# A change to a kernel

A Trainium2 kernel in Tile for eight cores. Each change is traced through the code before it is run; then its result is given, and at the end why.

## The inputs

From the reference program:

~~~python
D_MODEL = 1024
BATCH = 1
SEQ = 1024
DEPTH = 1
CHUNK = 64
N_HEADS_SB = 8
HEAD_DIM_SB = 64
D_SB = N_HEADS_SB * HEAD_DIM_SB
N_GROUPS_SGU = 8
GROUP_DIM_SGU = 64
D_SGU = N_GROUPS_SGU * GROUP_DIM_SGU
SGU_CHUNK = 128
Q_BLOCK = 128
EPS = 1e-6
IN_WIDTHS = (D_SB, D_SB, D_SB, D_SB, D_SGU, D_SGU, D_SGU, D_MODEL, D_MODEL)
D_IN = 4 * D_SB + 3 * D_SGU + 2 * D_MODEL
kernel_name = 'stickbreak_sgu_gated_hybrid'
_drawn_inputs = setup_float32
def setup_float32(seed: int = 0) -> dict:
    key = jax.random.key(0)
    ks = jax.random.split(key, 13)
    f32 = jnp.float32
    x = jax.random.normal(ks[0], (BATCH, SEQ, D_MODEL), f32)
    norm_g = 1.0 + 0.1 * jax.random.normal(ks[1], (DEPTH, D_MODEL), f32)
    w_in = jax.random.normal(ks[2], (DEPTH, D_MODEL, D_IN), f32) * D_MODEL ** -0.5
    sgu_ln_g = 1.0 + 0.1 * jax.random.normal(ks[3], (DEPTH, N_GROUPS_SGU, GROUP_DIM_SGU), f32)
    sgu_ln_b = 0.1 * jax.random.normal(ks[4], (DEPTH, N_GROUPS_SGU, GROUP_DIM_SGU), f32)
    w_spatial = jax.random.normal(ks[5], (DEPTH, N_GROUPS_SGU, SGU_CHUNK, SGU_CHUNK), f32) * SGU_CHUNK ** -0.5
    b_spatial = 1.0 + 0.1 * jax.random.normal(ks[6], (DEPTH, N_GROUPS_SGU, SGU_CHUNK), f32)
    w_up_a = jax.random.normal(ks[7], (DEPTH, D_SB, D_MODEL), f32) * D_SB ** -0.5
    w_up_b = jax.random.normal(ks[8], (DEPTH, D_SGU, D_MODEL), f32) * D_SGU ** -0.5
    w_out = jax.random.normal(ks[9], (DEPTH, D_MODEL, D_MODEL), f32) * D_MODEL ** -0.5
    final_norm_g = 1.0 + 0.1 * jax.random.normal(ks[10], (D_MODEL,), f32)
    return {'x': x, 'norm_g': norm_g, 'w_in': w_in, 'sgu_ln_g': sgu_ln_g, 'sgu_ln_b': sgu_ln_b,
            'w_spatial': w_spatial, 'b_spatial': b_spatial, 'w_up_a': w_up_a, 'w_up_b': w_up_b,
            'w_out': w_out, 'final_norm_g': final_norm_g}
def setup_float32(seed=0):
    import zlib
    import numpy as np
    out = dict(_drawn_inputs(seed))
    spreads = {}
    factors = {'sgu_ln_g': 3.47, 'sgu_ln_b': 3.425, 'b_spatial': 2.735}
    for name, (base, spread) in spreads.items():
        noise = np.random.default_rng([zlib.crc32(name.encode()), seed]).standard_normal(out[name].shape)
        drawn = base * np.exp(spread * noise) if base else spread * noise
        out[name] = __import__('jax').numpy.asarray(drawn.astype(out[name].dtype))
    for name, factor in factors.items():
        out[name] = (out[name] * factor).astype(out[name].dtype)
    return out
def setup_inputs():
    return {k: jnp.asarray(v).astype(jnp.bfloat16) for k, v in setup_float32(0).items()}
~~~

## The kernel

This version passes the check below.

~~~python
from concourse import mybir
import concourse.bass as bass
from concourse.libnrt import PhysicalAddress, get_dma_mask_from_physical
from concourse.replica_groups import logical_to_physical_core_id
BF = mybir.dt.bfloat16
F32 = mybir.dt.float32
ACT = mybir.ActivationFunctionType
ALU = mybir.AluOpType
ENG = mybir.EngineType
EPS = 1e-6
def input_shard_spec():
    return {}
def kernel(tc, ins, outs):
    nc = tc.nc
    x, w_in = ins["x"][0], ins["w_in"][0]
    out = outs[0][0]
    mult, add = ALU.mult, ALU.add
    pid = nc.partition_id()
    def after(inst, dep, why):
        tc.add_manual_dep(inst.ins, dep.ins.name, mybir.DependencyInfo(mybir.DependencyClass.Sync, mybir.DependencyReason.DATA), reason=why)
    with (
        tc.sbuf_pool(name="cst", bufs=1) as cst,
        tc.sbuf_pool(name="big", bufs=1) as big,
        tc.sbuf_pool(name="wk", bufs=2) as wk,
        tc.psum_pool(name="psA", bufs=3) as psA,
        tc.psum_pool(name="psG", bufs=1) as psG,
    ):
        hTo = big.tile([128, 2, 4, 128], BF, name="hTo")
        hTall = big.tile([128, 2, 8, 4, 128], BF, name="hTall")
        hTh = [hTall[:, h] for h in range(2)]
        yb = big.tile([128, 8, 64], BF, name="yb")
        yb_r = big.tile([128, 8, 64], BF, name="yb_r")
        ya = [big.tile([128, 4, 64], BF, name=f"ya{c}") for c in range(2)]
        ya_r = [big.tile([64, 8, 64], BF, name=f"ya_r{c}") for c in range(2)]
        fin = [big.tile([128, 512], BF, name=f"fin{c}") for c in range(2)]
        fin_all = hTall[:].rearrange("p h r k o -> p (h r k o)").rearrange("p (s d) -> p s d", s=8)
        with tc.collective(
            replica_groups=[list(range(8))],
            shared_outs=[hTall[:], yb_r[:], ya_r[0][:], ya_r[1][:]],
            sems=7,
        ) as cc, tc.manual_schedule(engines={ENG.PE, ENG.Activation, ENG.DVE, ENG.Pool, ENG.SP}):
            xa = big.tile([128, 1024], BF, name="xa")
            nc.sync.dma_start(out=xa[:], in_=x[bass.ds(pid * 128, 128), :])
            xo = big.tile([128, 1024], BF, name="xo")
            xr = x.rearrange("(m s a) d -> s m a d", m=8, s=8)
            gbc = cst.tile([128, 1024], BF, name="gbc")
            nc.scalar.dma_start(out=gbc[:], in_=ins["norm_g"][0:1, :].to_broadcast([128, 1024]))
            nc.sync.dma_start(out=xo[:], in_=xr[bass.ds(pid, 1)].rearrange("o m a d -> (o m) a d"))
            epst = cst.tile([128, 1], F32, name="epst")
            nc.gpsimd.memset(epst[:], EPS)
            ident = cst.tile([128, 128], BF, name="ident")
            nc.gpsimd.memset(ident[:], 1.0)
            nc.gpsimd.affine_select(out=ident[:], in_=ident[:], compare_op=ALU.is_equal, fill=0.0, base=0, pattern=[[-1, 128]], channel_multiplier=1)
            wg = big.tile([128, 8, 2048], BF, name="wg")
            wg_src = w_in[:, 3584:5632].rearrange("(k p) c -> p k c", p=128)
            for k in range(0, 8, 4):
                nc.sync.dma_start(out=wg[:, k:k + 4, 0:512], in_=wg_src[:, k:k + 4, 0:512])
            wqk = big.tile([128, 8, 2, 64], BF, name="wqk")
            wn = big.tile([128, 8, 5, 64], BF, name="wn")
            def load_seg(eng, dst, seg):
                eng.dma_start(out=dst, in_=w_in[:, bass.ds(pid * 64 + seg * 512, 64)].rearrange("(k p) c -> p k c", p=128))
            load_seg(nc.sync, wqk[:, :, 0, :], 0)
            load_seg(nc.sync, wqk[:, :, 1, :], 1)
            phalf = cst.tile([128, 8], F32, name="phalf")
            nc.gpsimd.memset(phalf[:], -0.5)
            negtri = cst.tile([128, 128], BF, name="negtri")
            nc.gpsimd.memset(negtri[:], -1.0)
            nc.gpsimd.affine_select(out=negtri[:], in_=negtri[:], compare_op=ALU.is_ge, fill=0.0, base=0, pattern=[[-1, 128]], channel_multiplier=1)
            negones = cst.tile([128, 128], BF, name="negones")
            nc.gpsimd.memset(negones[:], -1.0)
            mneg = cst.tile([128, 128], BF, name="mneg")
            nc.gpsimd.memset(mneg[:], 0.0)
            nc.gpsimd.affine_select(out=mneg[:], in_=mneg[:], compare_op=ALU.is_gt, fill=-30000.0, base=0, pattern=[[1, 128]], channel_multiplier=-1)
            m01 = cst.tile([128, 128], BF, name="m01")
            nc.gpsimd.memset(m01[:], 1.0)
            nc.gpsimd.affine_select(out=m01[:], in_=m01[:], compare_op=ALU.is_gt, fill=0.0, base=0, pattern=[[1, 128]], channel_multiplier=-1)
            pairm = cst.tile([128, 128], F32, name="pairm")
            nc.gpsimd.memset(pairm[:], 0.0)
            for base in (0, 64, -64):
                nc.gpsimd.affine_select(out=pairm[:], in_=pairm[:], compare_op=ALU.not_equal, fill=1.0, base=base, pattern=[[-1, 128]], channel_multiplier=1)
            def norm_t(src, dst):
                junk = wk.tile([128, 1024], BF, name="junk")
                ss = wk.tile([128, 1], F32, name="ss")
                rs = wk.tile([128, 1], F32, name="rs")
                nc.scalar.activation(junk[:], src[:], ACT.Square, accum_out=ss[:])
                nc.scalar.activation(ss[:], ss[:], ACT.Sqrt, scale=1.0 / 1024, bias=epst[:])
                xg = wk.tile([128, 1024], BF, name="xg")
                nc.vector.tensor_mul(xg[:], src[:], gbc[:])
                nc.vector.reciprocal(rs[:], ss[:])
                xs = wk.tile([128, 1024], BF, name="xs")
                for h in range(2):
                    nc.vector.tensor_scalar(xs[:, h * 512:(h + 1) * 512], xg[:, h * 512:(h + 1) * 512], rs[:], None, mult)
                for h in range(2):
                    pt = psA.tile([128, 4, 128], BF, name="pt", tag="A")
                    for k in range(4):
                        nc.tensor.transpose(pt[:, k, :], xs[:, (h * 4 + k) * 128:(h * 4 + k + 1) * 128], ident[:])
                    if h == 0:
                        nc.vector.tensor_copy(dst[:, h], pt[:])
                    else:
                        nc.scalar.activation(dst[:, h], pt[:], ACT.Copy)
            hTa = big.tile([128, 2, 4, 128], BF, name="hTa")
            norm_t(xa, hTa)
            ag = []
            for h in range(2):
                cc.remote_dma_broadcast_einops(hTh[h].rearrange("p r k o -> p r (k o)"), hTa[:, h].rearrange("p k o -> p (k o)"), remote_sem=cc.sems[h], repeat="R p f -> S p R f")
                ag.append(cc.triggers[-1])
            norm_t(xo, hTo)
            cc.wait_inc(cc.sems[0], 16, acquire=[hTh[0]])
            cc.wait_inc(cc.sems[1], 16, acquire=[hTh[1]])
            for s in range(5):
                load_seg(nc.gpsimd, wn[:, :, s, :], s + 2)
            lngb = cst.tile([128, 64], BF, name="lngb")
            lnbb = cst.tile([128, 64], BF, name="lnbb")
            wsp = cst.tile([128, 128], BF, name="wsp")
            bsp = cst.tile([128, 1], BF, name="bsp")
            d = nc.sync.dma_start(out=wsp[:], in_=ins["w_spatial"][0, bass.ds(pid, 1)].rearrange("o t s -> (o t) s"))
            after(d, ag[1], "weights behind the gather")
            nc.sync.dma_start(out=lngb[:], in_=ins["sgu_ln_g"][0, bass.ds(pid, 1), :].to_broadcast([128, 64]))
            nc.sync.dma_start(out=lnbb[:], in_=ins["sgu_ln_b"][0, bass.ds(pid, 1), :].to_broadcast([128, 64]))
            nc.sync.dma_start(out=bsp[:], in_=ins["b_spatial"][0, bass.ds(pid, 1)].rearrange("o t -> t o"))
            for q in range(1, 4):
                for k in range(0, 8, 4):
                    nc.sync.dma_start(out=wg[:, k:k + 4, q * 512:(q + 1) * 512], in_=wg_src[:, k:k + 4, q * 512:(q + 1) * 512])
            wub = big.tile([128, 4, 1024], BF, name="wub")
            wua = big.tile([128, 4, 1024], BF, name="wua")
            wo = big.tile([128, 8, 1024], BF, name="wo")
            nc.sync.dma_start(out=wub[:], in_=ins["w_up_b"][0].rearrange("(k p) d -> p k d", p=128))
            nc.sync.dma_start(out=wua[:], in_=ins["w_up_a"][0].rearrange("(k p) d -> p k d", p=128))
            nc.sync.dma_start(out=wo[:], in_=ins["w_out"][0].rearrange("(k p) d -> p k d", p=128))
            xo2 = big.tile([128, 2, 512], BF, name="xo2")
            fg = cst.tile([128, 512], BF, name="fg")
            xc = x.rearrange("(c n s a) (h e) -> c h s n a e", c=2, n=4, s=8, h=2)
            for h in range(2):
                for c in range(2):
                    nc.sync.dma_start(out=xo2[h * 64:(h + 1) * 64, c, :], in_=xc[c, h, bass.ds(pid, 1)].rearrange("o n a e -> (o n) a e"))
                nc.sync.dma_start(out=fg[h * 64:(h + 1) * 64, :], in_=ins["final_norm_g"].rearrange("(h d) -> h d", h=2)[h:h + 1, :].to_broadcast([64, 512]))
            tg = big.tile([128, 16, 128], BF, name="tg")
            graw = big.tile([128, 4, 128], F32, name="graw")
            def gates_mm(q):
                pg = psA.tile([128, 4, 128], F32, name="pg", tag="A")
                for i in range(4):
                    m = q * 4 + i
                    for k in range(8):
                        nc.tensor.matmul(pg[:, i, :], wg[:, k, m * 128:(m + 1) * 128], hTo[:, k // 4, k % 4, :], start=(k == 0), stop=(k == 7))
                return pg
            pg = gates_mm(0)
            nc.vector.tensor_copy(graw[:], pg[:])
            qT = big.tile([64, 1024], BF, name="qT")
            kT = big.tile([64, 1024], BF, name="kT")
            pq = [psA.tile([128, 512], F32, name=f"pq{c}", tag="A") for c in range(2)]
            for h in range(2):
                for c in (1, 0):
                    for k in range(4):
                        rhs = hTh[h][:, c * 4:(c + 1) * 4, k, :]
                        nc.tensor.matmul(pq[c][:], wqk[:, h * 4 + k].rearrange("p a c -> p (a c)"), rhs, start=(h == 0 and k == 0), stop=(h == 1 and k == 3))
            for c in (1, 0):
                cs = slice(c * 512, (c + 1) * 512)
                nc.scalar.activation(qT[:, cs], pq[c][0:64, :], ACT.Copy, scale=0.125)
                nc.vector.tensor_copy(kT[:, cs], pq[c][64:128, :])
            raw = big.tile([128, 8, 5, 64], BF, name="raw")
            def nat_block(b):
                pn = psA.tile([128, 320], F32, name="pn", tag="A")
                for k in range(8):
                    nc.tensor.matmul(pn[:], hTh[k // 4][:, b, k % 4, :], wn[:, k].rearrange("p a c -> p (a c)"), start=(k == 0), stop=(k == 7))
                nc.vector.tensor_copy(raw[:, b].rearrange("p a c -> p (a c)"), pn[:])
            groups = [
                [(1, 4, 0), (1, 5, 512), (1, 7, 896)],
                [(0, 0, 0), (0, 1, 512), (0, 3, 896)],
                [(1, 6, 0), (0, 2, 256)],
                [(1, 0, 0), (1, 1, 512)],
                [(1, 2, 0), (1, 3, 512)],
            ]
            gw = [1024, 1024, 512, 1024, 1024]
            gtag = ["g0", "g1", "g2", "g0", "g1"]
            where = {(c, j): (g, off) for g, gr in enumerate(groups) for c, j, off in gr}
            SP = [big.tile([128, gw[g]], BF, name=f"SP{g}") for g in range(5)]
            W = [big.tile([128, gw[g]], BF, name=f"W{g}") for g in range(5)]
            PS = {}
            def tstart(c, j):
                return max(j * 128, c * 512)
            def cols(t, c, j, b0, b1):
                g, off = where[(c, j)]
                o = off - tstart(c, j)
                return t[g][:, o + b0 * 128:o + b1 * 128]
            def phase1(g):
                ps = psG.tile([128, gw[g]], F32, name=f"ps{g}", tag=gtag[g])
                PS[g] = ps
                for c, j, off in groups[g]:
                    t0, t1 = tstart(c, j), (c + 1) * 512
                    nc.tensor.matmul(ps[:, off:off + t1 - t0], kT[:, j * 128:(j + 1) * 128], qT[:, t0:t1], start=(off % 512 == 0), stop=False, skip_group_check=True)
                nc.scalar.activation(SP[g][:], ps[:], ACT.Softplus)
            def masks(g):
                for c, j, off in groups[g]:
                    if j * 128 >= c * 512:
                        sl = SP[g][:, off:off + 128]
                        nc.vector.tensor_mul(sl, sl, m01[:])
            R = {}
            def rsum(c, j):
                top, lo = c * 4 + 3, max(j + 2, c * 4)
                n = (top + 1 - lo) * 128
                r = big.tile([128, n], BF, name=f"R{c}_{j}")
                s1 = cols(SP, c, j + 1, lo, top + 1)
                if lo == j + 2:
                    nc.vector.tensor_add(r[:, :128], s1[:, :128], cols(SP, c, j + 2, lo, lo + 1))
                    if n > 128:
                        r1, _ = R[(c, j + 1)]
                        nc.vector.tensor_add(r[:, 128:n], s1[:, 128:n], r1[:, :n - 128])
                else:
                    r1, lo1 = R[(c, j + 1)]
                    assert lo1 == lo
                    nc.vector.tensor_add(r[:], s1, r1[:])
                R[(c, j)] = (r, lo)
            def phase2(g):
                ps = PS[g]
                for c, j, off in groups[g]:
                    top = c * 4 + 3
                    t0, t1 = tstart(c, j), (c + 1) * 512
                    n = t1 - t0
                    mm = []
                    if j * 128 >= c * 512:
                        mm.append((off, 128, ident[:], mneg[:]))
                    if j < top:
                        lo = max(j + 1, c * 4)
                        if j + 1 >= c * 4:
                            mm.append((off + (j + 1) * 128 - t0, 128, negones[:], cols(SP, c, j + 1, j + 1, j + 2)))
                            lo = j + 2
                        if lo <= top:
                            r, rlo = R[(c, j)]
                            mm.append((off + lo * 128 - t0, (top + 1 - lo) * 128, negones[:], r[:, (lo - rlo) * 128:(top + 1 - rlo) * 128]))
                    mm.append((off, n, negtri[:], SP[g][:, off:off + n]))
                    for i, (o, m, l, r) in enumerate(mm):
                        nc.tensor.matmul(ps[:, o:o + m], l, r, start=False, stop=(i == len(mm) - 1), skip_group_check=True)
                nc.scalar.activation(W[g][:], ps[:], ACT.Exp)
            sz = big.tile([128, 8, 2, 64], BF, name="sz")
            def av(c):
                po = psA.tile([128, 4, 64], F32, name="po", tag="A")
                for b in range(4):
                    bb = c * 4 + b
                    for j in range(bb + 1):
                        nc.tensor.matmul(po[:, b, :], cols(W, c, j, bb, bb + 1), raw[:, j, 0, :], start=(j == 0), stop=(j == bb))
                nc.vector.tensor_tensor(ya[c][:], po[:], sz[:, c * 4:c * 4 + 4, 0, :], mult)
                cc.remote_dma_broadcast_einops(ya_r[c][:], ya[c][:], remote_sem=cc.sems[2 + c], rearrange="R (S a) n c -> S (n a) R c", sizes={"a": 16})
                cc.wait_inc(cc.sems[2 + c], 16, acquire=[ya_r[c][:]])
            phase1(0)
            phase1(1)
            phase1(2)
            nat_block(0)
            nat_block(1)
            masks(0)
            masks(1)
            masks(2)
            for c in (1, 0):
                rsum(c, c * 4 + 1)
                rsum(c, c * 4)
            nat_block(2)
            nat_block(3)
            phase2(0)
            phase2(1)
            phase2(2)
            nat_block(4)
            nat_block(5)
            rsum(1, 3)
            phase1(3)
            phase1(4)
            nat_block(6)
            nat_block(7)
            rsum(1, 2)
            rsum(1, 1)
            rsum(1, 0)
            gel = big.tile([128, 8, 2, 64], F32, name="gel")
            nc.scalar.activation(gel[:], raw[:, :, 2:4, :], ACT.Gelu_apprx_tanh)
            th = big.tile([128, 8, 2, 64], BF, name="th")
            nc.scalar.activation(th[:], raw[:, :, 1:5:3, :], ACT.Tanh, scale=0.5)
            pg = gates_mm(1)
            phase2(3)
            phase2(4)
            nc.scalar.activation(tg[:, 0:4, :], graw[:], ACT.Tanh, scale=0.5)
            nc.scalar.activation(tg[:, 4:8, :], pg[:], ACT.Tanh, scale=0.5)
            nc.vector.scalar_tensor_tensor(sz[:, :, 0, :], th[:, :, 0, :], 1.0, raw[:, :, 1, :], add, mult)
            av(0)
            st = big.tile([128, 8, 6], F32, name="st")
            for n in range(8):
                nc.vector.bn_stats(st[:, n, :], gel[:, n, 1, :])
            sm = {k: big.tile([128, 8], F32, name=f"sm_{k}") for k in ("mu", "df", "d2", "v", "v2", "v3", "rs", "nm")}
            nc.vector.tensor_add(sm["mu"][:], st[:, :, 1], st[:, :, 4])
            nc.vector.tensor_sub(sm["df"][:], st[:, :, 1], st[:, :, 4])
            nc.vector.tensor_add(sm["v"][:], st[:, :, 2], st[:, :, 5])
            nc.vector.tensor_mul(sm["d2"][:], sm["df"][:], sm["df"][:])
            nc.vector.tensor_scalar(sm["nm"][:], sm["mu"][:], 0.5, None, mult)
            nc.vector.scalar_tensor_tensor(sm["v2"][:], sm["d2"][:], 16.0, sm["v"][:], mult, add)
            nc.vector.tensor_scalar(sm["v3"][:], sm["v2"][:], 1.0 / 64, EPS, mult, add)
            nc.gpsimd.tensor_tensor(sm["rs"][:], sm["v3"][:], phalf[:], ALU.pow)
            nc.vector.scalar_tensor_tensor(sz[:, :, 1, :], th[:, :, 1, :], 1.0, raw[:, :, 4, :], add, mult)
            vn = big.tile([128, 8, 64], F32, name="vn")
            vnb = big.tile([128, 8, 64], BF, name="vnb")
            sh = [128, 8, 64]
            nc.vector.tensor_tensor(vn[:], gel[:, :, 1, :], sm["nm"][:].unsqueeze(2).to_broadcast(sh), ALU.subtract)
            nc.vector.memset(wsp[0:64, 64:128], 0.0)
            bspf = cst.tile([128, 1], F32, name="bspf")
            nc.vector.tensor_copy(bspf[:], bsp[:])
            nc.vector.tensor_tensor(vn[:], vn[:], sm["rs"][:].unsqueeze(2).to_broadcast(sh), mult)
            nc.vector.tensor_tensor(vn[:], vn[:], lngb[:].unsqueeze(1).to_broadcast(sh), mult)
            nc.vector.tensor_tensor(vnb[:], vn[:], lnbb[:].unsqueeze(1).to_broadcast(sh), add)
            wspT = cst.tile([128, 128], BF, name="wspT")
            pw = psA.tile([128, 128], BF, name="pw", tag="A")
            nc.tensor.transpose(pw[:], wsp[:], ident[:])
            nc.vector.tensor_copy(wspT[:], pw[:])
            pg = gates_mm(2)
            nc.scalar.activation(tg[:, 8:12, :], pg[:], ACT.Tanh, scale=0.5)
            av(1)
            pm = psA.tile([128, 8, 64], F32, name="pm", tag="A")
            nc.tensor.matmul(pm[:], wspT[:], vnb[:], start=True, stop=True)
            ybt = big.tile([128, 8, 64], BF, name="ybt")
            nc.vector.scalar_tensor_tensor(ybt[:], pm[:], bspf[:], gel[:, :, 0, :], add, mult)
            nc.vector.tensor_mul(yb[:], ybt[:], sz[:, :, 1, :])
            cc.remote_dma_broadcast_einops(yb_r[:], yb[:], remote_sem=cc.sems[4], rearrange="R (S a) n c -> S (n a) R c", sizes={"a": 16})
            cc.wait_inc(cc.sems[4], 16, acquire=[yb_r[:]])
            pg = gates_mm(3)
            nc.scalar.activation(tg[:, 12:16, :], pg[:], ACT.Tanh, scale=0.5)
            def up_a(c):
                pT2 = psA.tile([128, 4, 64], BF, name="pT2", tag="A")
                for k in range(4):
                    nc.tensor.transpose(pT2[:, k, :], ya_r[c][:].rearrange("p r c -> p (r c)")[:, k * 128:(k + 1) * 128], ident[0:64, 0:64])
                yaT = wk.tile([128, 4, 64], BF, name="yaT")
                nc.vector.tensor_copy(yaT[:], pT2[:])
                pa = psA.tile([128, 8, 64], F32, name="pa", tag="A")
                for m in range(8):
                    for k in range(4):
                        nc.tensor.matmul(pa[:, m, :], wua[:, k, m * 128:(m + 1) * 128], yaT[:, k, :], start=(k == 0), stop=(k == 3))
                mA = wk.tile([128, 8, 64], F32, name="mA")
                nc.vector.scalar_tensor_tensor(mA[:], tg[:, 0:8, c * 64:(c + 1) * 64], 1.0, pa[:], add, mult)
                return mA
            mA0 = up_a(0)
            pT = psA.tile([128, 4, 128], BF, name="pT", tag="A")
            for k in range(4):
                nc.tensor.transpose(pT[:, k, :], yb_r[:].rearrange("p r c -> p (r c)")[:, k * 128:(k + 1) * 128], ident[:])
            ybT = big.tile([128, 4, 128], BF, name="ybT")
            nc.vector.tensor_copy(ybT[:], pT[:])
            mB = big.tile([128, 8, 128], F32, name="mB")
            pb = psG.tile([128, 8, 128], F32, name="pb", tag="g0")
            for m in range(8):
                for k in range(4):
                    nc.tensor.matmul(pb[:, m, :], wub[:, k, m * 128:(m + 1) * 128], ybT[:, k, :], start=(k == 0), stop=(k == 3))
            for hh in range(2):
                hs = slice(hh * 4, hh * 4 + 4)
                nc.vector.scalar_tensor_tensor(mB[:, hs, :], tg[:, 8 + hh * 4:12 + hh * 4, :], 1.0, pb[:, hs, :], add, mult)
            def finish(i, c, mA):
                mT = wk.tile([128, 8, 64], BF, name="mT")
                po2 = psA.tile([128, 512], F32, name="po2", tag="A")
                for hh in range(2):
                    hs = slice(hh * 4, hh * 4 + 4)
                    nc.vector.tensor_add(mT[:, hs, :], mA[:, hs, :], mB[:, hs, c * 64:(c + 1) * 64])
                for k in range(8):
                    for h in range(2):
                        nc.tensor.matmul(po2[h * 64:(h + 1) * 64, :], mT[:, k, :], wo[:, k, h * 512:(h + 1) * 512], start=(k == 0), stop=(k == 7))
                y = wk.tile([128, 512], F32, name="y")
                s2 = wk.tile([128, 1], F32, name="s2")
                r2 = wk.tile([128, 1], F32, name="r2")
                junk2 = wk.tile([128, 512], BF, name="junk2")
                nc.vector.scalar_tensor_tensor(y[:], po2[:], 0.25, xo2[:, c, :], mult, add)
                nc.scalar.activation(junk2[:], y[:], ACT.Square, accum_out=s2[:])
                pss = psA.tile([128, 1], F32, name="pss", tag="A")
                nc.tensor.matmul(pss[:], pairm[:], s2[:], start=True, stop=True)
                nc.scalar.activation(s2[:], pss[:], ACT.Sqrt, scale=1.0 / 1024, bias=epst[:])
                nc.vector.reciprocal(r2[:], s2[:])
                nc.vector.scalar_tensor_tensor(fin[c][:], y[:], r2[:], fg[:], mult, mult)
            finish(0, 0, mA0)
            mA1 = up_a(1)
            finish(1, 1, mA1)
            for arm in tc.SwitchCoreId([ENG.Pool], n=128):
                rank = arm.logical % 8
                first = arm.logical - rank
                phys = [logical_to_physical_core_id(first + r, arm.node_id_4) for r in range(8)]
                masks_in = [get_dma_mask_from_physical(p, phys[0]) for p in phys]
                to = PhysicalAddress.from_phys(phys[0], node_id=arm.node_id_4)
                for c in range(2):
                    for h in range(2):
                        cc.remote_dma(fin_all[c * 64:(c + 1) * 64, rank, h * 512:(h + 1) * 512], fin[c][h * 64:(h + 1) * 64, :], remote_sem=cc.sems[5 + c], pid=to.pnc, routing_id=to.rid, dma_engine_mask=masks_in[rank])
                if rank == 0:
                    for c in range(2):
                        cc.wait_inc(cc.sems[5 + c], 2 * sum(m.bit_count() for m in masks_in), acquire=[fin_all[c * 64:(c + 1) * 64]])
            orow = out.rearrange("(c n s a) d -> c n a s d", c=2, n=4, s=8)
            for c in range(2):
                for n in range(4):
                    o = c * 64 + n * 16
                    (nc.sync, nc.scalar)[n % 2].dma_start(out=orow[c, n], in_=fin_all[o:o + 16])
~~~

## The check

Each version is built for the chip and then run in the instruction-level simulator with its race detector on. The run must end, and the outputs must be finite and agree with the reference within bounds. A version can fail by a data race, a semaphore race, a deadlock, NaN or inf, wrong values, a read of memory that it has not written, or a refusal by the build. The simulator fills memory that was never written with NaN and refuses most reads of bytes that still belong to an earlier tile. Tile gives a tile its slot at its first write; tiles of one tag take their slots in the order in which the code first writes them, while other ready work may be reordered; a deadlock over slots is found when the kernel is built.

## Change 1, to the kernel above

~~~diff
--- before.py
+++ after.py
@@ -16,8 +16,6 @@
     out = outs[0][0]
     mult, add = ALU.mult, ALU.add
     pid = nc.partition_id()
-    def after(inst, dep, why):
-        tc.add_manual_dep(inst.ins, dep.ins.name, mybir.DependencyInfo(mybir.DependencyClass.Sync, mybir.DependencyReason.DATA), reason=why)
     with (
         tc.sbuf_pool(name="cst", bufs=1) as cst,
         tc.sbuf_pool(name="big", bufs=1) as big,
@@ -25,44 +23,46 @@
         tc.psum_pool(name="psA", bufs=3) as psA,
         tc.psum_pool(name="psG", bufs=1) as psG,
     ):
-        hTo = big.tile([128, 2, 4, 128], BF, name="hTo")
-        hTall = big.tile([128, 2, 8, 4, 128], BF, name="hTall")
-        hTh = [hTall[:, h] for h in range(2)]
+        hTo = big.tile([128, 8, 8, 16], BF, name="hTo")
+        hT = big.tile([128, 8, 1024], BF, name="hT")
         yb = big.tile([128, 8, 64], BF, name="yb")
         yb_r = big.tile([128, 8, 64], BF, name="yb_r")
         ya = [big.tile([128, 4, 64], BF, name=f"ya{c}") for c in range(2)]
         ya_r = [big.tile([64, 8, 64], BF, name=f"ya_r{c}") for c in range(2)]
         fin = [big.tile([128, 512], BF, name=f"fin{c}") for c in range(2)]
-        fin_all = hTall[:].rearrange("p h r k o -> p (h r k o)").rearrange("p (s d) -> p s d", s=8)
+        fin_all = hT
         with tc.collective(
             replica_groups=[list(range(8))],
-            shared_outs=[hTall[:], yb_r[:], ya_r[0][:], ya_r[1][:]],
-            sems=7,
+            shared_outs=[hT[:], yb_r[:], ya_r[0][:], ya_r[1][:]],
+            sems=5,
         ) as cc, tc.manual_schedule(engines={ENG.PE, ENG.Activation, ENG.DVE, ENG.Pool, ENG.SP}):
-            xa = big.tile([128, 1024], BF, name="xa")
-            nc.sync.dma_start(out=xa[:], in_=x[bass.ds(pid * 128, 128), :])
-            xo = big.tile([128, 1024], BF, name="xo")
-            xr = x.rearrange("(m s a) d -> s m a d", m=8, s=8)
-            gbc = cst.tile([128, 1024], BF, name="gbc")
-            nc.scalar.dma_start(out=gbc[:], in_=ins["norm_g"][0:1, :].to_broadcast([128, 1024]))
-            nc.sync.dma_start(out=xo[:], in_=xr[bass.ds(pid, 1)].rearrange("o m a d -> (o m) a d"))
-            epst = cst.tile([128, 1], F32, name="epst")
-            nc.gpsimd.memset(epst[:], EPS)
+            xt = big.tile([128, 8, 1024], BF, name="xt")
+            wqk = big.tile([128, 8, 2, 64], BF, name="wqk")
+            wn = big.tile([128, 8, 5, 64], BF, name="wn")
+            def load_seg(eng, dst, seg):
+                return eng.dma_start(out=dst, in_=w_in[:, bass.ds(pid * 64 + seg * 512, 64)].rearrange("(k p) c -> p k c", p=128))
+            for b in range(4):
+                nc.sync.dma_start(out=xt[:, b, :], in_=x[b * 128:(b + 1) * 128, :])
+            ngr = cst.tile([8, 128], BF, name="ngr")
+            nc.scalar.dma_start(out=ngr[:], in_=ins["norm_g"][0].rearrange("(k p) -> k p", p=128))
+            load_seg(nc.sync, wqk[:, :, 0, :], 0)
+            load_seg(nc.sync, wqk[:, :, 1, :], 1)
+            for b in range(4, 8):
+                nc.sync.dma_start(out=xt[:, b, :], in_=x[b * 128:(b + 1) * 128, :])
+            for s in range(5):
+                load_seg(nc.sync, wn[:, :, s, :], s + 2)
+            wg = big.tile([128, 8, 2048], BF, name="wg")
+            wg_src = w_in[:, 3584:5632].rearrange("(k p) c -> p k c", p=128)
             ident = cst.tile([128, 128], BF, name="ident")
             nc.gpsimd.memset(ident[:], 1.0)
             nc.gpsimd.affine_select(out=ident[:], in_=ident[:], compare_op=ALU.is_equal, fill=0.0, base=0, pattern=[[-1, 128]], channel_multiplier=1)
-            wg = big.tile([128, 8, 2048], BF, name="wg")
-            wg_src = w_in[:, 3584:5632].rearrange("(k p) c -> p k c", p=128)
-            for k in range(0, 8, 4):
-                nc.sync.dma_start(out=wg[:, k:k + 4, 0:512], in_=wg_src[:, k:k + 4, 0:512])
-            wqk = big.tile([128, 8, 2, 64], BF, name="wqk")
-            wn = big.tile([128, 8, 5, 64], BF, name="wn")
-            def load_seg(eng, dst, seg):
-                eng.dma_start(out=dst, in_=w_in[:, bass.ds(pid * 64 + seg * 512, 64)].rearrange("(k p) c -> p k c", p=128))
-            load_seg(nc.sync, wqk[:, :, 0, :], 0)
-            load_seg(nc.sync, wqk[:, :, 1, :], 1)
+            epst = cst.tile([128, 1], F32, name="epst")
+            nc.gpsimd.memset(epst[:], EPS)
             phalf = cst.tile([128, 8], F32, name="phalf")
             nc.gpsimd.memset(phalf[:], -0.5)
+            m01 = cst.tile([128, 128], BF, name="m01")
+            nc.gpsimd.memset(m01[:], 1.0)
+            nc.gpsimd.affine_select(out=m01[:], in_=m01[:], compare_op=ALU.is_gt, fill=0.0, base=0, pattern=[[1, 128]], channel_multiplier=-1)
             negtri = cst.tile([128, 128], BF, name="negtri")
             nc.gpsimd.memset(negtri[:], -1.0)
             nc.gpsimd.affine_select(out=negtri[:], in_=negtri[:], compare_op=ALU.is_ge, fill=0.0, base=0, pattern=[[-1, 128]], channel_multiplier=1)
@@ -71,54 +71,65 @@
             mneg = cst.tile([128, 128], BF, name="mneg")
             nc.gpsimd.memset(mneg[:], 0.0)
             nc.gpsimd.affine_select(out=mneg[:], in_=mneg[:], compare_op=ALU.is_gt, fill=-30000.0, base=0, pattern=[[1, 128]], channel_multiplier=-1)
-            m01 = cst.tile([128, 128], BF, name="m01")
-            nc.gpsimd.memset(m01[:], 1.0)
-            nc.gpsimd.affine_select(out=m01[:], in_=m01[:], compare_op=ALU.is_gt, fill=0.0, base=0, pattern=[[1, 128]], channel_multiplier=-1)
             pairm = cst.tile([128, 128], F32, name="pairm")
             nc.gpsimd.memset(pairm[:], 0.0)
             for base in (0, 64, -64):
                 nc.gpsimd.affine_select(out=pairm[:], in_=pairm[:], compare_op=ALU.not_equal, fill=1.0, base=base, pattern=[[-1, 128]], channel_multiplier=1)
-            def norm_t(src, dst):
+            gT = cst.tile([128, 8], BF, name="gT")
+            pg0 = psA.tile([128, 8], BF, name="pg0", tag="A")
+            nc.tensor.transpose(pg0[:], ngr[:], ident[0:8, 0:8])
+            nc.vector.tensor_copy(gT[:], pg0[:])
+            ss = cst.tile([128, 8], F32, name="ss")
+            rs = cst.tile([128, 8], F32, name="rs")
+            rhi = cst.tile([128, 8], BF, name="rhi")
+            rlo = cst.tile([128, 8], BF, name="rlo")
+            rsB = big.tile([128, 1024], F32, name="rsB")
+            qT = big.tile([64, 1024], BF, name="qT")
+            kT = big.tile([64, 1024], BF, name="kT")
+            def x_block(b):
                 junk = wk.tile([128, 1024], BF, name="junk")
-                ss = wk.tile([128, 1], F32, name="ss")
-                rs = wk.tile([128, 1], F32, name="rs")
-                nc.scalar.activation(junk[:], src[:], ACT.Square, accum_out=ss[:])
-                nc.scalar.activation(ss[:], ss[:], ACT.Sqrt, scale=1.0 / 1024, bias=epst[:])
-                xg = wk.tile([128, 1024], BF, name="xg")
-                nc.vector.tensor_mul(xg[:], src[:], gbc[:])
-                nc.vector.reciprocal(rs[:], ss[:])
-                xs = wk.tile([128, 1024], BF, name="xs")
-                for h in range(2):
-                    nc.vector.tensor_scalar(xs[:, h * 512:(h + 1) * 512], xg[:, h * 512:(h + 1) * 512], rs[:], None, mult)
-                for h in range(2):
-                    pt = psA.tile([128, 4, 128], BF, name="pt", tag="A")
-                    for k in range(4):
-                        nc.tensor.transpose(pt[:, k, :], xs[:, (h * 4 + k) * 128:(h * 4 + k + 1) * 128], ident[:])
-                    if h == 0:
-                        nc.vector.tensor_copy(dst[:, h], pt[:])
-                    else:
-                        nc.scalar.activation(dst[:, h], pt[:], ACT.Copy)
-            hTa = big.tile([128, 2, 4, 128], BF, name="hTa")
-            norm_t(xa, hTa)
-            ag = []
-            for h in range(2):
-                cc.remote_dma_broadcast_einops(hTh[h].rearrange("p r k o -> p r (k o)"), hTa[:, h].rearrange("p k o -> p (k o)"), remote_sem=cc.sems[h], repeat="R p f -> S p R f")
-                ag.append(cc.triggers[-1])
-            norm_t(xo, hTo)
-            cc.wait_inc(cc.sems[0], 16, acquire=[hTh[0]])
-            cc.wait_inc(cc.sems[1], 16, acquire=[hTh[1]])
-            for s in range(5):
-                load_seg(nc.gpsimd, wn[:, :, s, :], s + 2)
+                nc.scalar.activation(junk[:], xt[:, b, :], ACT.Square, accum_out=ss[:, b:b + 1])
+                pt = psA.tile([128, 8, 128], BF, name="pt", tag="A")
+                for k in range(8):
+                    nc.tensor.transpose(pt[:, k, :], xt[:, b, k * 128:(k + 1) * 128], ident[:])
+                nc.vector.tensor_tensor(hT[:, :, b * 128:(b + 1) * 128], pt[:], gT[:].unsqueeze(2).to_broadcast([128, 8, 128]), mult)
+            def row_scale(c):
+                b4 = slice(c * 4, c * 4 + 4)
+                nc.scalar.activation(rs[:, b4], ss[:, b4], ACT.Sqrt, scale=1.0 / 1024, bias=epst[:])
+                nc.vector.reciprocal(rs[:, b4], rs[:, b4])
+                nc.vector.tensor_copy(rhi[:, b4], rs[:, b4])
+                nc.vector.tensor_sub(rlo[:, b4], rs[:, b4], rhi[:, b4])
+            def row_bcast(c):
+                pr = psG.tile([128, 512], F32, name="pr", tag="g2")
+                for b in range(4):
+                    bb = c * 4 + b
+                    for i, r in enumerate((rhi, rlo)):
+                        nc.tensor.matmul(pr[:, b * 128:(b + 1) * 128], r[:, bb:bb + 1].to_broadcast([128, 128]), ident[:], start=(i == 0), stop=(i == 1))
+                nc.scalar.activation(rsB[:, c * 512:(c + 1) * 512], pr[:], ACT.Copy)
+            def qk(c):
+                cs = slice(c * 512, (c + 1) * 512)
+                pq = psA.tile([128, 512], F32, name="pq", tag="A")
+                for k in range(8):
+                    nc.tensor.matmul(pq[:], wqk[:, k].rearrange("p a c -> p (a c)"), hT[:, k, cs], start=(k == 0), stop=(k == 7))
+                nc.vector.tensor_tensor(kT[:, cs], pq[64:128, :], rsB[64:128, cs], mult)
+                nc.vector.scalar_tensor_tensor(qT[:, cs], pq[0:64, :], 0.125, rsB[0:64, cs], mult, mult)
+            for b in range(4):
+                x_block(b)
+            row_scale(0)
+            row_bcast(0)
+            qk(0)
+            for b in range(4, 8):
+                x_block(b)
+            row_scale(1)
             lngb = cst.tile([128, 64], BF, name="lngb")
             lnbb = cst.tile([128, 64], BF, name="lnbb")
             wsp = cst.tile([128, 128], BF, name="wsp")
             bsp = cst.tile([128, 1], BF, name="bsp")
-            d = nc.sync.dma_start(out=wsp[:], in_=ins["w_spatial"][0, bass.ds(pid, 1)].rearrange("o t s -> (o t) s"))
-            after(d, ag[1], "weights behind the gather")
+            nc.sync.dma_start(out=wsp[:], in_=ins["w_spatial"][0, bass.ds(pid, 1)].rearrange("o t s -> (o t) s"))
             nc.sync.dma_start(out=lngb[:], in_=ins["sgu_ln_g"][0, bass.ds(pid, 1), :].to_broadcast([128, 64]))
             nc.sync.dma_start(out=lnbb[:], in_=ins["sgu_ln_b"][0, bass.ds(pid, 1), :].to_broadcast([128, 64]))
             nc.sync.dma_start(out=bsp[:], in_=ins["b_spatial"][0, bass.ds(pid, 1)].rearrange("o t -> t o"))
-            for q in range(1, 4):
+            for q in range(4):
                 for k in range(0, 8, 4):
                     nc.sync.dma_start(out=wg[:, k:k + 4, q * 512:(q + 1) * 512], in_=wg_src[:, k:k + 4, q * 512:(q + 1) * 512])
             wub = big.tile([128, 4, 1024], BF, name="wub")
@@ -135,34 +146,19 @@
                     nc.sync.dma_start(out=xo2[h * 64:(h + 1) * 64, c, :], in_=xc[c, h, bass.ds(pid, 1)].rearrange("o n a e -> (o n) a e"))
                 nc.sync.dma_start(out=fg[h * 64:(h + 1) * 64, :], in_=ins["final_norm_g"].rearrange("(h d) -> h d", h=2)[h:h + 1, :].to_broadcast([64, 512]))
             tg = big.tile([128, 16, 128], BF, name="tg")
-            graw = big.tile([128, 4, 128], F32, name="graw")
             def gates_mm(q):
                 pg = psA.tile([128, 4, 128], F32, name="pg", tag="A")
                 for i in range(4):
                     m = q * 4 + i
                     for k in range(8):
-                        nc.tensor.matmul(pg[:, i, :], wg[:, k, m * 128:(m + 1) * 128], hTo[:, k // 4, k % 4, :], start=(k == 0), stop=(k == 7))
+                        nc.tensor.matmul(pg[:, i, :], wg[:, k, m * 128:(m + 1) * 128], hTo[:, k].rearrange("p m a -> p (m a)"), start=(k == 0), stop=(k == 7))
                 return pg
-            pg = gates_mm(0)
-            nc.vector.tensor_copy(graw[:], pg[:])
-            qT = big.tile([64, 1024], BF, name="qT")
-            kT = big.tile([64, 1024], BF, name="kT")
-            pq = [psA.tile([128, 512], F32, name=f"pq{c}", tag="A") for c in range(2)]
-            for h in range(2):
-                for c in (1, 0):
-                    for k in range(4):
-                        rhs = hTh[h][:, c * 4:(c + 1) * 4, k, :]
-                        nc.tensor.matmul(pq[c][:], wqk[:, h * 4 + k].rearrange("p a c -> p (a c)"), rhs, start=(h == 0 and k == 0), stop=(h == 1 and k == 3))
-            for c in (1, 0):
-                cs = slice(c * 512, (c + 1) * 512)
-                nc.scalar.activation(qT[:, cs], pq[c][0:64, :], ACT.Copy, scale=0.125)
-                nc.vector.tensor_copy(kT[:, cs], pq[c][64:128, :])
             raw = big.tile([128, 8, 5, 64], BF, name="raw")
             def nat_block(b):
                 pn = psA.tile([128, 320], F32, name="pn", tag="A")
                 for k in range(8):
-                    nc.tensor.matmul(pn[:], hTh[k // 4][:, b, k % 4, :], wn[:, k].rearrange("p a c -> p (a c)"), start=(k == 0), stop=(k == 7))
-                nc.vector.tensor_copy(raw[:, b].rearrange("p a c -> p (a c)"), pn[:])
+                    nc.tensor.matmul(pn[:], hT[:, k, b * 128:(b + 1) * 128], wn[:, k].rearrange("p a c -> p (a c)"), start=(k == 0), stop=(k == 7))
+                nc.vector.tensor_scalar(raw[:, b].rearrange("p a c -> p (a c)"), pn[:], rs[:, b:b + 1], None, mult)
             groups = [
                 [(1, 4, 0), (1, 5, 512), (1, 7, 896)],
                 [(0, 0, 0), (0, 1, 512), (0, 3, 896)],
@@ -239,29 +235,34 @@
                     for j in range(bb + 1):
                         nc.tensor.matmul(po[:, b, :], cols(W, c, j, bb, bb + 1), raw[:, j, 0, :], start=(j == 0), stop=(j == bb))
                 nc.vector.tensor_tensor(ya[c][:], po[:], sz[:, c * 4:c * 4 + 4, 0, :], mult)
-                cc.remote_dma_broadcast_einops(ya_r[c][:], ya[c][:], remote_sem=cc.sems[2 + c], rearrange="R (S a) n c -> S (n a) R c", sizes={"a": 16})
-                cc.wait_inc(cc.sems[2 + c], 16, acquire=[ya_r[c][:]])
+                cc.remote_dma_broadcast_einops(ya_r[c][:], ya[c][:], remote_sem=cc.sems[c], rearrange="R (S a) n c -> S (n a) R c", sizes={"a": 16})
+                cc.wait_inc(cc.sems[c], 16, acquire=[ya_r[c][:]])
+            phase1(1)
+            row_bcast(1)
+            qk(1)
+            own = bass.ds(pid * 16, 16)
+            nc.gpsimd.tensor_tensor(hTo[:], hT[:].rearrange("p k (m a) -> p k m a", a=128)[:, :, :, own], rsB[:].rearrange("p (m a) -> p m a", a=128)[:, :, own].unsqueeze(1).to_broadcast([128, 8, 8, 16]), mult)
+            masks(1)
+            nat_block(0)
+            phase1(2)
             phase1(0)
-            phase1(1)
-            phase1(2)
-            nat_block(0)
             nat_block(1)
+            masks(2)
+            rsum(0, 1)
+            rsum(0, 0)
             masks(0)
-            masks(1)
-            masks(2)
-            for c in (1, 0):
-                rsum(c, c * 4 + 1)
-                rsum(c, c * 4)
+            rsum(1, 5)
+            rsum(1, 4)
             nat_block(2)
             nat_block(3)
-            phase2(0)
             phase2(1)
             phase2(2)
+            phase2(0)
             nat_block(4)
-            nat_block(5)
             rsum(1, 3)
             phase1(3)
             phase1(4)
+            nat_block(5)
             nat_block(6)
             nat_block(7)
             rsum(1, 2)
@@ -271,11 +272,12 @@
             nc.scalar.activation(gel[:], raw[:, :, 2:4, :], ACT.Gelu_apprx_tanh)
             th = big.tile([128, 8, 2, 64], BF, name="th")
             nc.scalar.activation(th[:], raw[:, :, 1:5:3, :], ACT.Tanh, scale=0.5)
-            pg = gates_mm(1)
+            pg = [gates_mm(0)]
             phase2(3)
             phase2(4)
-            nc.scalar.activation(tg[:, 0:4, :], graw[:], ACT.Tanh, scale=0.5)
-            nc.scalar.activation(tg[:, 4:8, :], pg[:], ACT.Tanh, scale=0.5)
+            pg.append(gates_mm(1))
+            for q in range(2):
+                nc.scalar.activation(tg[:, q * 4:q * 4 + 4, :], pg[q][:], ACT.Tanh, scale=0.5)
             nc.vector.scalar_tensor_tensor(sz[:, :, 0, :], th[:, :, 0, :], 1.0, raw[:, :, 1, :], add, mult)
             av(0)
             st = big.tile([128, 8, 6], F32, name="st")
@@ -313,8 +315,8 @@
             ybt = big.tile([128, 8, 64], BF, name="ybt")
             nc.vector.scalar_tensor_tensor(ybt[:], pm[:], bspf[:], gel[:, :, 0, :], add, mult)
             nc.vector.tensor_mul(yb[:], ybt[:], sz[:, :, 1, :])
-            cc.remote_dma_broadcast_einops(yb_r[:], yb[:], remote_sem=cc.sems[4], rearrange="R (S a) n c -> S (n a) R c", sizes={"a": 16})
-            cc.wait_inc(cc.sems[4], 16, acquire=[yb_r[:]])
+            cc.remote_dma_broadcast_einops(yb_r[:], yb[:], remote_sem=cc.sems[2], rearrange="R (S a) n c -> S (n a) R c", sizes={"a": 16})
+            cc.wait_inc(cc.sems[2], 16, acquire=[yb_r[:]])
             pg = gates_mm(3)
             nc.scalar.activation(tg[:, 12:16, :], pg[:], ACT.Tanh, scale=0.5)
             def up_a(c):
@@ -375,12 +377,12 @@
                 to = PhysicalAddress.from_phys(phys[0], node_id=arm.node_id_4)
                 for c in range(2):
                     for h in range(2):
-                        cc.remote_dma(fin_all[c * 64:(c + 1) * 64, rank, h * 512:(h + 1) * 512], fin[c][h * 64:(h + 1) * 64, :], remote_sem=cc.sems[5 + c], pid=to.pnc, routing_id=to.rid, dma_engine_mask=masks_in[rank])
+                        cc.remote_dma(fin_all[c * 64:(c + 1) * 64, rank, h * 512:(h + 1) * 512], fin[c][h * 64:(h + 1) * 64, :], remote_sem=cc.sems[3 + c], pid=to.pnc, routing_id=to.rid, dma_engine_mask=masks_in[rank])
                 if rank == 0:
                     for c in range(2):
-                        cc.wait_inc(cc.sems[5 + c], 2 * sum(m.bit_count() for m in masks_in), acquire=[fin_all[c * 64:(c + 1) * 64]])
+                        cc.wait_inc(cc.sems[3 + c], 2 * sum(m.bit_count() for m in masks_in), acquire=[fin_all[c * 64:(c + 1) * 64]])
             orow = out.rearrange("(c n s a) d -> c n a s d", c=2, n=4, s=8)
             for c in range(2):
                 for n in range(4):
                     o = c * 64 + n * 16
-                    (nc.sync, nc.scalar)[n % 2].dma_start(out=orow[c, n], in_=fin_all[o:o + 16])
+                    (nc.sync, nc.scalar)[c * (n % 2)].dma_start(out=orow[c, n], in_=fin_all[o:o + 16])
~~~

### Trace

1. The diff in order.
   - `after` is removed; `hTo` becomes [128,8,8,16], `hTall` becomes `hT` [128,8,1024], and `fin_all = hT`.
   - `sems` goes from 7 to 5. `xa`, `xo`, `gbc` and the gather are replaced by loads of all of `x` into `xt`. `wn` loads move from Pool to SP.
   - `m01` is built earlier. `ngr`, `gT`, `ss`, `rs`, `rhi`, `rlo`, `rsB`, `x_block`, `row_scale`, `row_bcast` (PSUM tag g2) and `qk` (tag A) are new.
   - The `wsp` load loses its manual edge; `wg` loads run over `range(4)`; `graw` goes.
   - `gates_mm` and `nat_block` use new layouts, and `raw` is scaled by `rs`.
   - Semaphore indices become 0,1 (ya), 2 (yb), 3,4 (fin). Phases, masks and rsums are reordered; Pool forms `hTo`; two `pg` tiles live together; output DMA queues change.

2. Token layout. The old `xo` row m*16+a was token m*128+pid*16+a. The new read views `hT` as (m a), a=128, sliced by `own = bass.ds(pid * 16, 16)`: for pid=3, m=2, a=5 that is 256+48+5=309, stored at column 2*16+5=37. The old formula gives the same token and column.

3. Normalisation algebra. `x_block` writes x·g transposed, unscaled. In `row_bcast`, stationary `r[:, bb:bb+1].to_broadcast([128, 128])` against `ident` gives out[m,n]=r[n] on every partition, and rhi+rlo recovers nearly all of rs. `qk` multiplies columns by `rsB`; `nat_block` multiplies rows by `rs[:, b:b+1]`, where the partition is the token. Each consumer therefore carries rs exactly once, and q keeps its 0.125. `gT[p,k]` is norm_g[k*128+p], from an [8,128] load transposed with `ident[0:8,0:8]`.

4. Accumulation in `pr`. Four column groups share one bank, each with start at i=0 and stop at i=1. Does the start for b=1 damage b=0? The PSUM page of the Trainium skill says a first matmul clears bits, not data, and group b=0 is already complete. Values stay. Later `phase1(2)` reuses g2: (1,6) starts at offset 0, clearing the bank's bits, and (0,2) at 256 with start False finds clear bits and overwrites.

5. PSUM size. `pt` is 8*128*2=2048 B, one bank; `pr` and `pq` are 2048 B. psA takes three banks, g0 and g1 two each, g2 one: eight in all. The bf16 transposes into `pt` write unit-step runs of 128, and `pg0` an even run of 8, which the paired-word rule permits.

6. Slot order and deadlock. Tag g2: pr(0), pr(1), ps2. ACT order is squares 0–3, sqrt, rsB copy 0, squares 4–7, sqrt, Softplus 1, rsB copy 1. Softplus 1 needs `phase1(1)`, whose operands are kT/qT columns 0–511 from `qk(0)`: group 1 is (0,0),(0,1),(0,3), all inside. DVE reaches `qk(0)` after rhi/rlo(0), and PE has issued `row_bcast(0)` by then. No loop arises. Groups 2 and 0 follow `qk(1)`, so their columns exist.
   Tag g1: ps1 is freed by W[1] before ps4; g0: ps0 by W[0] before ps3. For tag A, `gates_mm(0)` and `gates_mm(1)` hold two slots until the Tanh pair; `po` takes the third, needing an earlier `pn` whose DVE evacuation is queued ahead. Both Tanh reads are independent of `po`, so the next tiles get slots too.

7. Reordered rsums. `rsum(0,1)` reads (0,2) block 3 and (0,3) diagonal; these are SP2 and SP1, and masks 1 and 2 come earlier. `rsum(0,0)` reads (0,1), the masked (0,2) diagonal and R(0,1). `rsum(1,5)` reads (1,6) and (1,7), with `masks(0)` done; `rsum(1,4)` follows. `phase2(1)` uses R(0,0) and R(0,1); `phase2(2)` has (1,6) using only SP(1,7), and (0,2) using SP(0,3). All are written before use.

8. Operand legality. `kT` takes one PSUM input and one SBUF input, both at partition 64, output at 0; the different-quadrant hang in the Vector page needs two SBUF tensor inputs. The Pool multiply reads SBUF only, so PSUM is untouched. Its `rsB` pattern has free dims 8 (step 0), 8, 16: three, within a three-dim form. The `hT` pattern's k and m dims merge (1024=8*128). Can Pool use pid? The earlier kernel issued `load_seg(nc.gpsimd, ...)` with the same pid, which establishes the value on that queue. A register offset on a Pool compute operand is new; offsets are pid*32 B and pid*64 B, element aligned.

9. Space. The big pool adds up to about 175,800 B, cst about 4,000 B, and wk twice about 8,710 B: near 197,200 B, or 192.6 KiB. About 208 KiB is usable on trn2, leaving some 15 KiB.

10. Semaphores. ya uses `cc.sems[0]` and `[1]`, yb `[2]`, fin `[3 + c]`, that is 3 and 4; five exist. Each has one kind of incrementer and one wait: 16 for the broadcasts, `2 * sum(...)` for two sends per core. No index overlaps.

11. The reused `hT` on rank 0. Peers write `fin` into it remotely. The removed gather waits had tied all cores together early; can a peer's `fin` land before core 0 has finished with `hT`? A peer's `fin[0]` needs `mB`, which needs `yb_r`, hence core 0's yb. That yb depends on `pm`, a PE product issued after all `nat_block`, `qk` and gate blocks 0–2, and the TensorE page states that MATMULs complete in program order. The PE readers of `hT` are covered.
    The remaining reader is the Pool multiply. `gates_mm(0)` reads `hTo`, so PE waits for that multiply; it precedes `pm` in PE order. Later gates read `hTo`, not `hT`. DVE's writes of `hT` precede its PE readers. The chain closes for every reader.

12. First remote writes. `ya_r` and `yb_r` are written by nobody locally and are listed in `shared_outs`. How the collective signals entry readiness is not printed. The removed `after` edge only ordered weight loads behind the gather; `wsp` keeps its data dependency to the transpose and memset.

13. Output. `fin_all[o:o + 16]` is [16,8,1024], matching `orow[c, n]` as (a,s,d). `[c * (n % 2)]` picks SP for c=0 and alternates for c=1; both queues are valid. Off rank 0, `hT` holds its local values, so every byte read has been written.

14. Weighing. No certain fault was met. The riskiest new access is the remote write of `fin` into locally used `hT`; it is closed by `gates_mm` reading `hTo` and by the yb wait `cc.wait_inc(cc.sems[2], 16, acquire=[yb_r[:]])`. The register-offset Pool multiply is the remaining build uncertainty. A pass is forecast.

Verdict before the run: it passes the check (chance of passing: 80 in 100).

### Result

The version passed the check.

## Why change 1 passed

A near version read memory that it had not written, or went out of bounds:

~~~text
concourse.bass_interp.WorkerFailure: Worker process crashed during simulation: 1 (exit code 1), 2 (exit code 1), 3 (exit code 1), 4 (exit code 1), 5 (exit code 1), 6 (exit code 1), 7 (exit code 1), 8 (exit code 1)
Worker 1 raised RuntimeError: Attempt to read data for sbuf tensor SP2_353 (id: 58) accessed memory that's uninitialized
(The other workers' errors are in this exception's `raised`, and on stderr.)
~~~

From that version to this one:

~~~diff
--- before.py
+++ after.py
@@ -244,5 +244,4 @@
             nc.gpsimd.tensor_tensor(hTo[:], hT[:].rearrange("p k (m a) -> p k m a", a=128)[:, :, :, own], rsB[:].rearrange("p (m a) -> p m a", a=128)[:, :, own].unsqueeze(1).to_broadcast([128, 8, 8, 16]), mult)
             masks(1)
-            rsum(0, 1)
             nat_block(0)
             phase1(2)
@@ -250,4 +249,5 @@
             nat_block(1)
             masks(2)
+            rsum(0, 1)
             rsum(0, 0)
             masks(0)
~~~

The place most likely to break is the reordered use of `SP`. `rsum(0, 1)` calls `cols(SP, c, j + 2, lo, lo + 1)` with lo = 3 and, for its other operand, `cols(SP, c, j + 1, ...)`, which is (0,2). By `[(1, 6, 0), (0, 2, 256)]` that block lives in `SP[2]`; the columns read here, 384 to 511, are written only by the Softplus inside `phase1(2)`, since `masks(2)` rewrites only the diagonals at 0 and 256. In the passing order `phase1(2)` and `masks(2)` both stand before `rsum(0, 1)`, so the bytes are written first.

The near version had `rsum(0, 1)` directly after `masks(1)`, ahead of `phase1(2)`. Its message names `SP2_353` as uninitialized, which is that operand. The rule, from the message and the code: in this kernel a read traced before the first write of the bytes it reads gets no dependency on that later write.

The rest of the order holds too: `rsum(0, 0)` reads the (0,2) diagonal after `masks(2)`, and `rsum(1, 5)` and `rsum(1, 4)` follow `masks(0)`.

The remote writes into `hT` are held by data: each peer's `fin` needs core 0's `yb`, whose `pm` product comes after core 0's PE readers of `hT`, and `gates_mm(0)` waits for the Pool read through `hTo`.

On a chip. No chip run of this version is shown, and a pass in the simulator leaves that open.

The trace in hindsight. The forecast was right. Step 7 decided it: it placed (0,2) in SP2 and (0,3) in SP1 and checked that the writers come first.

Step 8's "The `hT` pattern's k and m dims merge (1024=8*128)" holds: k steps 1024 elements and m steps 128 over 8.

Step 6's "`po` takes the third" fits the code: `av(0)` is written after both Tanh reads, but its matmuls read only `W` and `raw`, so PE can reach it while both `pg` are still unread by ACT. The third of the three tag A slots was last held by the `pn` of `nat_block(7)`, which DVE evacuates without waiting for either Tanh. Between `gates_mm(0)` and `gates_mm(1)` stand only `phase2(3)` and `phase2(4)`, which allocate no tag A tile.

Step 12 left open how the collective signals entry readiness, which is not printed. The result settles, for the simulator only, the doubts about the Pool operand with a register offset and about entry.

To carry over. When a change reorders producer and consumer helper calls over tiles packed by a lookup table, map each consumer's operands to their tile and check that the call writing that tile is traced earlier.
